# A change to a kernel

A Trainium2 kernel in raw Bass. Each change is traced through the code before it is run; then its result is given, and at the end why.

## The inputs

From the reference program:

~~~python
D_MODEL = 1024
BATCH = 1
SEQ = 512
DEPTH = 4
N_MIXERS = 3
EXPAND = 2
D_INNER = EXPAND * D_MODEL
POOL_WINDOWS = (2, 4, 8, 16)
N_POOL_GROUPS = len(POOL_WINDOWS)
POOL_GROUP = D_INNER // N_POOL_GROUPS
CONV_WIDTH = 3
N_HEADS = 16
QK_NOPE_DIM = 128
QK_ROPE_DIM = 64
V_HEAD_DIM = D_INNER // N_HEADS
Q_LORA_RANK = 384
KV_LORA_RANK = 256
MLA_IN_DIM = Q_LORA_RANK + KV_LORA_RANK + QK_ROPE_DIM + D_INNER
ATTN_SCALE = (QK_NOPE_DIM + QK_ROPE_DIM) ** -0.5
ROPE_BASE = 10000.0
Q_BLOCK = 128
NORM_EPS = 1e-6
MAX_POS_OFFSET = 1024
N_POOL = (DEPTH + 2) // 3
N_CONV = (DEPTH + 1) // 3
N_MLA = DEPTH // 3
DEPTH_2 = 1
HEAD_DIM = 64
SWA_HEADS = 4
SWA_KV_HEADS = 2
SWA_WINDOW = 128
SWA_BLOCK = 128
MOBA_HEADS = 4
MOBA_BLOCK = 256
MOBA_TOPK = 3
MOBA_QCHUNK = 64
DN_HEADS = 4
DN_HEAD_DIM = 128
DN_CONV = 4
DN_CHUNK = 64
D_FF = 2816
FFN_CONV = 3
NEG_INF = -1e30
SWA_Q = SWA_HEADS * HEAD_DIM
SWA_KV = SWA_KV_HEADS * HEAD_DIM
MOBA_W = MOBA_HEADS * HEAD_DIM
def setup_inputs(seed=0):
    out = dict(first_inputs(seed))
    for name, value in second_inputs(seed + 1).items():
        if name != "x":
            out[name + "_2"] = value
    return out
def setup_inputs(seed=0):
    import zlib
    import numpy as np
    out = dict(_drawn_inputs(seed))
    spreads = {}
    factors = {'mla_norm': 8.0,
     'mla_q_norm': 8.0,
     'mla_kv_norm': 8.0,
     'swa_sinks_2': 64.0,
     'ffn_conv_b_2': 3.436}
    for name, (base, spread) in spreads.items():
        noise = np.random.default_rng([zlib.crc32(name.encode()), seed]).standard_normal(out[name].shape)
        drawn = base * np.exp(spread * noise) if base else spread * noise
        out[name] = __import__('jax').numpy.asarray(drawn.astype(out[name].dtype))
    for name, factor in factors.items():
        out[name] = (out[name] * factor).astype(out[name].dtype)
    return out
~~~

## The kernel

This version passes the check below. Parts that the changes do not touch are left out, as marked.

~~~python
import concourse.bass as bass
import concourse.mybir as mybir
from contextlib import ExitStack
F32 = mybir.dt.float32
F32R = mybir.dt.float32r
I32 = mybir.dt.int32
ALU = mybir.AluOpType
ACT = mybir.ActivationFunctionType
AX = mybir.AxisListType
P = 128
S = 512
D = 1024
DI = 2048
DT = D // P
IT = DI // P
FF = 2816
FT = FF // P
WINDOWS = (2, 4, 8, 16)
PAD = 16
CONV = 3
SCALE = (128 + 64) ** -0.5
# ... lines 22 to 27 stand in the diff
SLOPES_SWA, SLOPES_MOBA = SLOPES[0::2], SLOPES[1::2]
FAR = 1e32
RING = 4
BANKS = 4
PHASES = ("pool0", "conv", "mla", "pool1", "final", "mixer", "ffn")
# ... lines 33 to 55 left out
class Count:
    def __init__(self, start=0):
        self.n, self.i, self.per = start, None, 0
    def up(self, by=1):
        self.n += by
        return self.now()
    def now(self, ahead=0):
        return self.n + ahead if self.i is None else self.i * self.per + (self.n + ahead)
# ... lines 64 to 82 left out
def mixer_steps():
# ... lines 84 to 102 left out
    def attend(k):
        if 1 <= k <= PAIRS:
            dve.append(("nr", k - 1))
        if k < PAIRS:
            pe.append(("s", k))
            dve.append(("mx", k))
            act.append(("ex", k))
    def turn(k):
        if 1 <= k <= PAIRS:
            pe.append(("t", k - 1))
            act.append(("pc", k - 1))
    def values(k):
        if 2 <= k:
# ... lines 116 to 124 stand in the diff
        dve += [("st", c)] if c < CHUNKS - 1 else []
        if c % 2:
            act += [("osq", c // 2)]
        values(2 * c)
        attend(2 * c + 1)
# ... lines 130 to 141 left out
class Rolled:
    def __init__(self, eng, times, pers):
        self.times, self.pers, self.loop = times, pers, eng.Fori(0, times)
    def __enter__(self):
        i = self.loop.__enter__()
        for c, per in self.pers.items():
            c.enter(i, per)
        return i
    def __exit__(self, *a):
        self.loop.__exit__(*a)
        if a[0] is None:
            for c in self.pers:
                c.leave(self.times)
# ... lines 155 to 161 left out
def program(nc, x_in, stream, params_in, consts_in, consts2_in, pos_in, out, phases):
    ctx = ExitStack()
    with ctx:
        def sb(name, shape, dt=F32, on=ctx):
            return on.enter_context(nc.sbuf_tensor(name, shape, dt))
        def sem(name):
            return ctx.enter_context(nc.semaphore(name))
# ... lines 169 to 182 left out
        xh = sb("xh", [P, DT, S], F32R)
        xl = sb("xl", [P, DT, S], F32R)
        w_stage = sb("w_stage", [P, RING, S])
        w_hi = sb("w_hi", [P, RING, S], F32R)
        w_lo = sb("w_lo", [P, RING, S], F32R)
# ... lines 188 to 190 left out
        rstd = sb("rstd", [P, S])
# ... lines 192 to 214 left out
        yg = sb("yg", [P, 2, S], F32, zone)
# ... lines 216 to 268 left out
        cols = sb("cols", [P, 4, 68], F32, over)
# ... lines 270 to 278 left out
        proj = ctx.enter_context(nc.psum_tensor("proj", [P, BANKS, S], F32))
        aux = ctx.enter_context(nc.psum_tensor("aux", [P, 4, S], F32))
# ... lines 281 to 284 left out
        stage_free = sem("stage_free")
        hi_done = sem("hi_done")
        slot_free = sem("slot_free")
        taken = sem("taken")
        sq_done = sem("sq_done")
        xh_done = sem("xh_done")
        xl_done = sem("xl_done")
# ... lines 292 to 294 left out
        prod_done = sem("prod_done")
        ah_done = sem("ah_done")
        al_done = sem("al_done")
        silu_done = sem("silu_done")
        gate_done = sem("gate_done")
# ... lines 300 to 345 left out
        def par(name, f):
            at = f + PARAMS[name]
            return params[:, bass.ds(at, 1)]
# ... lines 349 to 352 left out
        units = n_units(phases)
        assert units % RING in (0, 2)
        @block.sync
        def _(sp):
# ... lines 357 to 366 left out
            if phases[-1] == "ffn":
                done = x_updates(phases)
                for h in range(4):
                    sp.wait_ge(x_done, DT * done - DT + 2 * h + 2)
                    sp.dma_start(out[:, 2 * h:2 * h + 2, :], x[:, 2 * h:2 * h + 2, :]).then_inc(stored, 16)
                sp.wait_ge(stored, 64)
            else:
                sp.wait_ge(x_done, DT * x_updates(phases) + 1)
# ... lines 375 to 377 left out
        def _(pool):
            pool.memset(ones[:, :], 1.0).then_inc(stage_free, RING)
            def lo(i, s):
                pool.wait_ge(hi_done, i * RING + (s + 1))
                pool.tensor_tensor(w_lo[:, s, :], w_stage[:, s, :], w_hi[:, s, :].bitcast(F32),
                                   ALU.subtract).then_inc(stage_free, 1)
# ... lines 384 to 389 left out
        def _(pe):
            unit, tile = Count(), Count()
            al = Count()
            squares = Count()
            def products(bank, blocks, rhs, first_wait=None, hold=False):
                if bank is None:
                    o = aux[:, 0, :]
                else:
                    o = proj[:, bank, :]
                    pe.wait_ge(taken, tile.now(1))
                for b in range(blocks):
                    if b % 4 == 0:
                        pe.wait_ge(stage_free, unit.now(1 + RING))
                        slot = unit.n % RING
                    if first_wait is not None:
                        first_wait(b)
                    cols = slice(b % 4 * P, b % 4 * P + P)
                    hi, lo = rhs(b)
                    pe.matmul(o, w_hi[:, slot, cols], hi, start=(b == 0), stop=False)
                    pe.matmul(o, w_hi[:, slot, cols], lo, start=False, stop=False)
                    mm = pe.matmul(o, w_lo[:, slot, cols], hi, start=False, stop=(b == blocks - 1))
                    if (b % 4 == 3 or b == blocks - 1) and not hold:
                        mm.then_inc(slot_free, 1)
                        unit.up()
                if bank is not None:
                    tile.up()
            def of_x(k):
# ... lines 417 to 427 stand in the diff
                for t in range(tiles % 4):
                    products(tile.n % BANKS, 8, of_x)
            def project_out(k_tiles, per_tile, al_first):
                with Rolled(pe, DT // 4, {unit: 4 * per_tile, tile: 4}):
                    for t in range(4):
                        products(tile.n % BANKS, k_tiles, of_act, (lambda k: pe.wait_ge(al_done, al_first + k + 1)) if t == 0 else None)
            x_norms = [-1 if phases[0] == "final" else 0]
            def stats():
# ... lines 436 to 446 stand in the diff
                pe.wait_ge(norm_done, 2)
                pe.matmul(aux[:, 1, :], ones[:, :], sum_kv[:, :], start=True, stop=True).then_inc(stat_done, 1)
                with Rolled(pe, 2, {unit: 8, tile: 4}):
                    for t in range(4):
                        products(tile.n % BANKS, 8, of_x)
# ... lines 452 to 455 left out
                def kv_tokens():
                    pe.wait_ge(taken, tile.now(1))
                    bank, slot = tile.n % BANKS, unit.n % RING
                    for blk in range(4):
                        toks = slice(blk * P, blk * P + P)
                        o = proj[:, bank, toks]
                        for k in range(2):
                            cols = slice((2 + k) * P, (3 + k) * P)
                            pe.matmul(o, lat_h[:, 3 + k, toks], w_hi[:, slot, cols], start=(k == 0), stop=False)
                            pe.matmul(o, lat_l[:, 3 + k, toks], w_hi[:, slot, cols], start=False, stop=False)
                            mm = pe.matmul(o, lat_h[:, 3 + k, toks], w_lo[:, slot, cols], start=False, stop=(k == 1))
                    mm.then_inc(slot_free, 1)
# ... lines 468 to 473 left out
                def scores(b, qb):
                    w = (qb + 1) * P
                    pe.wait_ge(exp_done, ex.now(1))
# ... lines 477 to 480 left out
                def turn(qb):
                    pe.wait_ge(probs_done, tr.now(1))
                    pe.wait_ge(pt_done, tr.now(1))
                    tr.up()
                    at = qb * (qb + 1) // 2
                    for kb in range(qb + 1):
                        mm = pe.transpose(aux[:, 3, kb * P:kb * P + P], pr[:, at + kb, :], con("ident", P))
                    mm.then_inc(turned, 1)
                def head(b, nxt, z):
# ... lines 490 to 501 left out
                    if z:
                        pe.wait_ge(og_done, heads.now())
# ... lines 504 to 508 left out
                    if z:
                        pe.wait_ge(z_taken, z_tiles.now(1))
                    pe.wait_ge(pt_done, tr.now(1))
                    for qb in range(4):
                        for kb in range(qb + 1):
                            mm = pe.matmul(aux[:, 0, qb * P:qb * P + P], vt[:, b, kb * P:kb * P + P],
                                           pt[:, qb * (qb + 1) // 2 + kb, :], start=(kb == 0), stop=(kb == qb))
# ... lines 516 to 522 stand in the diff
                q_up(); q_up(); k_up(); kv_tokens()
                first_scores(0)
                with Rolled(pe, 7, {unit: 8, tile: 8, ex: 8, tr: 8, z_tiles: 1, heads: 2}):
                    head(0, True, False)
                    head(1, True, True)
# ... lines 528 to 535 left out
            def per_block(h, b, stationary, moving, turn=False):
                for blk in range(4):
                    o = blocks_of(head_bank(h, b))[:, blk, :]
                    if turn:
                        mm = pe.transpose(o, moving(blk), con("ident", P))
                    else:
                        mm = pe.matmul(o, stationary(blk), moving(blk), start=True, stop=True)
# ... lines 543 to 546 left out
            def delta_products():
# ... lines 548 to 558 left out
                for blk in range(4):
                    mm = pe.transpose(head_bank(0, 0)[:, blk * 68:blk * 68 + 68], rows[0:68, blk * P:blk * P + P],
# ... lines 561 to 563 left out
                for h in HEADS:
                    if h == 0:
                        pe.wait_ge(mix_dve, DVE_STEP["cols"])
# ... lines 567 to 590 left out
            def inverse():
# ... lines 592 to 597 left out
                for l in range(1, LEVELS):
# ... lines 599 to 605 left out
                    for h in HEADS:
                        pe.wait_ge(mix_act, ACT_STEP[f"yc{l}", h])
                        mm = per_block(h, 0, lambda blk: y_mat[:, h, blk, :], lambda blk: xt[:, h, blk, :])
                        if l < LEVELS - 1:
                            mm = per_block(h, 1, lambda blk: xt[:, h, blk, :], lambda blk: y_mat[:, h, blk, :])
# ... lines 611 to 615 left out
            def chunk(c):
# ... lines 617 to 620 left out
                for h in HEADS:
                    o = banks(0)[r:r + CHUNK, h * P:h * P + P]
                    mm = pe.matmul(o, xt[:, h, blk, r:r + CHUNK], vbeta[:, h, blk, :], start=(h == 0), stop=(c == 0),
                                   skip_group_check=True)
                    if c:
                        mm = pe.matmul(o, vf[:, h, toks], state[:, h, :], start=False, stop=True,
# ... lines 627 to 635 left out
                for h in HEADS:
                    mm = pe.matmul(banks(1)[:, h * CHUNK:h * CHUNK + CHUNK], vnew[r:r + CHUNK, h * P:h * P + P],
# ... lines 638 to 640 left out
                if c < CHUNKS - 1:
                    for h in HEADS:
                        mm = pe.matmul(banks(0)[:, h * P:h * P + P], kdec[r:r + CHUNK, h, blk, :],
# ... lines 644 to 646 left out
            def attend(k):
                if k < PAIRS:
                    tl, qb, first, w = pair_of(k)
                    if k >= 2:
                        pe.wait_ge(mix_act, ACT_STEP["ex", k - 2])
                    for t in range(2):
                        head = 2 * (tl % 2) + t
                        if tl < 2:
                            part = slice(64 * (head // 2), 64 * (head // 2) + 64)
                            q, keys, dist, slope = a_q[part, head % 2, :], a_kv[part, 0, :], CONSTS2["dist_swa"] + 2 * P, head
                        else:
                            part = slice(64 * t, 64 * t + 64)
                            q, keys, dist, slope = b_q[part, tl - 2, :], b_k[part, tl - 2, :], CONSTS2["dist"] + 4 * P, 4 + head
                        o = pair_scores(k)[:, t, :]
                        pe.matmul(o, q[:, qb * P:qb * P + P], keys[:, first:first + w], start=True, stop=False)
                        mm = pe.matmul(o, slope_ident[:, slope, :], consts2[:, dist - w:dist], start=False, stop=True)
                    made(mm, ("s", k))
            def turn(k):
                if 1 <= k <= PAIRS:
# ... lines 666 to 670 left out
                    for t in range(2):
                        for kb_ in range(w // P):
                            mm = pe.transpose(banks(2 + t)[:, kb_ * P:kb_ * P + P],
                                              probs[:, k % 2, t, kb_ * P:kb_ * P + P], con("ident", P))
                    made(mm, ("t", k))
            def values(k):
# ... lines 677 to 682 left out
                for t in range(2):
                    head = 2 * (tl % 2) + t
                    at = 64 * (head // 2) if tl < 2 else P + 64 * head
                    for kb_ in range(w // P):
                        mm = pe.matmul(banks(1)[64 * t:64 * t + 64, 2 * P:3 * P],
# ... lines 688 to 691 left out
            def hybrid_mixer():
# ... lines 693 to 696 left out
                for blk in range(4):
                    if blk >= 2:
                        pe.wait_ge(mix_act, ACT_STEP["avc", blk - 2])
                    for i, v in enumerate((a_kv[:, 1, :], b_v[:, 0, :], b_v[:, 1, :])):
                        mm = pe.transpose(banks(4 * (blk % 2) + 1)[:, i * P:i * P + P], v[:, blk * P:blk * P + P], con("ident", P))
# ... lines 702 to 704 left out
                for c in range(CHUNKS):
# ... lines 706 to 710 left out
                    if c % 2:
                        pe.wait_ge(mix_act, max(ACT_STEP["osq", c // 2], ACT_STEP["mc", 2 * c - 2]))
                        for h in HEADS:
                            col = 3 * P + 4 * (c // 2) + h
                            mm = pe.matmul(banks(1)[:, col:col + 1], osq[:, c // 2 % 2, h, :], ones[:, 0:1],
# ... lines 716 to 723 left out
                for blk in range(4):
                    mm = pe.transpose(banks(0)[0:4, blk * P:blk * P + P], rc[:, blk * 4:blk * 4 + 4], con("ident", P))
# ... lines 726 to 733 left out
            for n, ph in enumerate(phases):
                if ph.startswith("pool"):
                    project_in(IT)
                    with Rolled(pe, 4, {unit: 12, tile: 8}) as g:
                        for t in range(4):
                            products(tile.n % BANKS, 8, of_x)
                        for t in range(4):
                            products(tile.n % BANKS, 4, lambda c: (act_h[:, g * 4 + (4 + c), :], act_l[:, g * 4 + (4 + c), :]),
                                     (lambda c: pe.wait_ge(al_done, al.n + IT)) if t == 0 else None)
# ... lines 743 to 767 left out
        def _(act):
            unit, tile = Count(), Count()
            sqs, hs, stds, als, prods, silus, gates, xs = (Count() for _ in range(8))
            def his(n):
                for _ in range(n):
                    u = unit.n
                    pair = (u // 2) % 2
                    value = 16 * (u // RING + 1)
                    if unit.i is not None:
                        value = unit.i * (unit.per // RING * 16) + value
                    act.wait_ge(loaded[pair], value)
                    act.wait_ge(slot_free, unit.now(1))
                    act.activation(w_hi[:, u % RING, :], w_stage[:, u % RING, :], ACT.Copy).then_inc(hi_done, 1)
                    unit.up()
            def square(of):
                if sqs.n > 1:
                    act.wait_ge(ssum_done, sqs.now() - 1)
                act.activation(sq[:, sqs.n % 2, :], of, ACT.Square).then_inc(sq_done, 1)
                sqs.up()
            def residual_tile(f, gain):
                square(x[:, f, :])
                if gain:
                    act.activation(xh[:, f, :], x[:, f, :], ACT.Identity, scale=par(gain, f)).then_inc(xh_done, 1)
                    hs.up()
            def deviation():
# ... lines 793 to 807 stand in the diff
                    act.wait_ge(x_done, xs.up())
                    residual_tile(f, gain)
                deviation()
            def operand(slot, wait, value):
                act.wait_ge(wait, value)
                act.activation(act_h[:, slot, :], prod[:, :], ACT.Copy).then_inc(ah_done, 1)
            def latent_attention(gain):
                act.dma_start(pos_i[:, :], pos_in).then_inc(pos_loaded, 16)
                for t in range(5):
                    his(2)
                    if t == 3:
                        act.wait_ge(angle_done, 1)
                        act.activation(cs[:, :], angle[:, :], ACT.Sin).then_inc(cs_done, 1)
                    act.wait_ge(taken, tile.up() + BANKS)
                    square(lat[:, t, :])
                his(2)
                tile.up()
                his(2)
                for bank, n in ((0, 384), (1, 256)):
# ... lines 827 to 830 left out
                    act.activation(std[:, :], aux[:, bank, :], ACT.Sqrt, bias=con("eps"), scale=1.0 / n).then_inc(std_done, 1)
# ... lines 832 to 838 left out
                for t in range(8):
                    if t >= 4:
                        his(2)
                    act.wait_ge(taken, tile.up() + BANKS)
                    act.activation(zs[:, t, :], zs[:, t, :], ACT.Silu).then_inc(silu_done, 1)
# ... lines 844 to 852 left out
                def head(nxt, z):
# ... lines 854 to 862 left out
                    if z is not None:
                        his(2)
                        act.wait_ge(z_taken, zts.up() + 1)
                        act.activation(zs[:, z, :], zs[:, z, :], ACT.Silu).then_inc(silu_done, 1)
# ... lines 867 to 878 left out
                for k in range(IT):
                    if k == 0:
                        act.wait_ge(og_done, IT)
                    act.activation(act_h[:, k, :], og[:, k, :], ACT.Copy).then_inc(ah_done, 1)
            def hybrid_mixer():
                act.dma_start(consts2[:, :], consts2_in).then_inc(consts2_loaded, 16)
                ins = Count()
                def conv_tile(n, to, square_to=None):
                    act.wait_ge(conv_done, n + 1)
                    act.activation(to, cy[:, n % 2, :], ACT.Silu).then_inc(heads_in, 1)
                    ins.up()
                    if square_to is not None:
                        act.wait_ge(heads_in, ins.now())
                        act.activation(square_to, to, ACT.Square).then_inc(heads_in, 1)
                        ins.up()
                for i in range(8):
                    his(2)
                    tile.up()
                    conv_tile(i, kf[:, i, :] if i < 4 else qf[:, i - 4, :], squares8[:, i, :])
                his(2)
                tile.up()
                for i in range(4):
                    his(2)
                    tile.up()
                    conv_tile(8 + i, vf[:, i, :])
# ... lines 904 to 924 left out
                for h in HEADS:
                    act.wait_ge(taken, tile.now() - 5 + h + BANKS)
                    made(act.activation(zc[:, h, :], zc[:, h, :], ACT.Silu), ("zs", h))
                act.wait_ge(mix_dve, DVE_STEP["cols"])
# ... lines 929 to 967 left out
                def attend(k):
                    if k < PAIRS:
                        tl, qb, first, w = pair_of(k)
                        act.wait_ge(mix_dve, DVE_STEP["mx", k])
                        for t in range(2):
                            e = act.activation(probs[:, k % 2, t, 0:w], pair_scores(k)[:, t, :], ACT.Exp,
                                               bias=soft[:, k % 2, 0, t:t + 1], accum_out=soft[:, k % 2, 1, t:t + 1])
                        if tl < 2:
                            e = act.activation(soft[:, k % 2, 2, :], soft[:, k % 2, 2, :], ACT.Exp)
                        made(e, ("ex", k))
                def turn(k):
                    if 1 <= k <= PAIRS:
# ... lines 980 to 982 left out
                        made(act.activation(probs_t[:, k % 2, :, 0:w], proj[:, 2:4, 0:w], ACT.Copy), ("pc", k))
                def values(k):
                    if k < 2:
                        return
                    k -= 2
                    tl, qb = k // 4, k % 4
# ... lines 989 to 998 stand in the diff
                                        banks(1)[:, 0:4 * CHUNK].rearrange("p (h k) -> p h k", k=CHUNK), ACT.Copy), ("oc", c))
                    if c % 2:
                        toks = slice(c // 2 * P, c // 2 * P + P)
                        made(act.activation(osq[:, c // 2 % 2, :, :], mixed[:, 4:8, toks], ACT.Square), ("osq", c // 2))
                    values(2 * c)
                    attend(2 * c + 1)
# ... lines 1005 to 1018 left out
            for f in range(DT):
                act.wait_ge(x_loaded[f // 2], 16)
                residual_tile(f, phases[0] != "final" and NORM_OF[phases[0]])
                if f == 3:
                    his(2)
                if f == 6:
                    his(2)
            deviation()
            for n, ph in enumerate(phases):
                nxt = NORM_OF[phases[n + 1]] if split_after(n) else None
                if ph.startswith("pool"):
                    with Rolled(act, 4, {unit: 8, tile: 4, prods: 4}) as g:
                        for t in range(4):
                            his(2)
                            tile.up()
                            operand(g * 4 + (4 + t), prod_done, prods.up())
                    with Rolled(act, 4, {unit: 12, tile: 8, silus: 4}) as g:
                        for t in range(4):
                            his(2)
                            act.wait_ge(taken, tile.up() + BANKS)
                            act.activation(z4[:, t, :], z4[:, t, :], ACT.Silu).then_inc(silu_done, 1)
                            silus.up()
                        for t in range(4):
                            his(1)
                            operand(g * 4 + t, taken, tile.up() + BANKS)
                    out_tiles(4, nxt)
                if ph == "conv":
                    with Rolled(act, IT, {unit: 8, tile: 4, silus: 1, prods: 1}) as f:
                        for t in range(4):
                            his(2)
                            tile.up()
                        act.wait_ge(taken, tile.now() + BANKS)
                        act.activation(zb[:, :], zb[:, :], ACT.Silu).then_inc(silu_done, 1)
                        silus.up()
                        operand(f, prod_done, prods.up())
                    out_tiles(4, nxt)
                if ph == "mla":
                    latent_attention(nxt)
                    out_tiles(4, nxt)
                if ph == "final":
# ... lines 1059 to 1065 stand in the diff
                    with Rolled(act, FT // 2, {unit: 8, tile: 4, gates: 2, silus: 2, prods: 2}) as i:
                        for t in range(2):
                            his(4)
                            tile.up(2)
                            act.wait_ge(gate_done, gates.up())
# ... lines 1071 to 1077 stand in the diff
            sqs, hs, stds, prods, als, silus, gates, xs = (Count() for _ in range(8))
            def link(ins):
                ins.then_inc(dve_step, 1)
                dve.wait_ge(dve_step, step.up())
            def bank(n_units):
                unit.up(n_units)
                dve.wait_ge(slot_free, unit.now() + RING)
                return proj[:, tile.n % BANKS, :]
            def take(ins):
                ins.then_inc(taken, 1)
                dve.wait_ge(taken, tile.up() + BANKS)
            def add_square():
                dve.wait_ge(sq_done, sqs.up())
                dve.tensor_tensor(ssum[:, :], ssum[:, :], sq[:, (sqs.n - 1) % 2, :], ALU.add).then_inc(ssum_done, 1)
                dve.wait_ge(ssum_done, sqs.now())
            def residual_tile(f, gain):
                add_square()
                if gain:
                    dve.wait_ge(xh_done, hs.up())
                    dve.scalar_tensor_tensor(xl[:, f, :], x[:, f, :], par(gain, f), xh[:, f, :].bitcast(F32),
                                             ALU.mult, ALU.subtract).then_inc(xl_done, 1)
            def deviation():
                stds.up()
# ... lines 1101 to 1122 stand in the diff
                        residual_tile(f - 1, gain)
                if gain:
                    residual_tile(DT - 1, gain)
                if gain:
                    deviation()
            def rest(slot):
                als.up()
                dve.wait_ge(ah_done, als.now())
                dve.tensor_tensor(act_l[:, slot, :], prod[:, :], act_h[:, slot, :].bitcast(F32),
                                  ALU.subtract).then_inc(al_done, 1)
                dve.wait_ge(al_done, als.now())
# ... lines 1134 to 1143 left out
            def latent_attention():
                for t in range(5):
                    take(dve.tensor_tensor(lat[:, t, :], bank(2), rstd[:, :], ALU.mult))
                    dve.wait_ge(sq_done, sqs.up())
                    total = ssum if t < 3 else sum_kv
                    if t == 3:
                        dve.tensor_copy(total[:, :], sq[:, (sqs.n - 1) % 2, :]).then_inc(ssum_done, 1)
                    else:
                        dve.tensor_tensor(total[:, :], total[:, :], sq[:, (sqs.n - 1) % 2, :], ALU.add).then_inc(ssum_done, 1)
                    dve.wait_ge(ssum_done, sqs.now())
# ... lines 1154 to 1267 left out
            def hybrid_mixer():
# ... lines 1269 to 1272 left out
                def conv_tile(n, f):
# ... lines 1274 to 1278 left out
                    for k in (1, 2, 3):
                        ins = dve.scalar_tensor_tensor(y_, cpad[:, k:k + S], par("dn_conv", f + 12 * k), y_, ALU.mult, ALU.add)
# ... lines 1281 to 1330 left out
                made(dve.tensor_copy(cols[:, :, :], head_bank(0, 0)[:, 0:4 * 68].rearrange("p (b k) -> p b k", k=68)), "cols")
# ... lines 1332 to 1344 left out
                for h in HEADS:
                    dve.wait_ge(mix_pe, PE_STEP["bg", h])
                    for blk in range(4):
                        ins = dve.scalar_tensor_tensor(decay_of(h)[:, blk, :], head_bank(h, 0)[:, blk * P:blk * P + P],
# ... lines 1349 to 1395 left out
                def attend(k):
                    if 1 <= k <= PAIRS:
                        n = k - 1
                        tl, qb, first, w = pair_of(n)
                        sums = soft[:, n % 2, 1, :]
                        dve.wait_ge(mix_act, ACT_STEP["ex", n])
                        if tl < 2:
                            link(dve.tensor_tensor(sums, sums, soft[:, n % 2, 2, :], ALU.add))
                        link(dve.reciprocal(sums, sums))
                        for t in range(2):
                            ins = dve.tensor_scalar(probs[:, n % 2, t, 0:w], probs[:, n % 2, t, 0:w], sums[:, t:t + 1], None, ALU.mult)
                        made(ins, ("nr", n))
                    if k < PAIRS:
                        tl, qb, first, w = pair_of(k)
                        nmax, rest_of = soft[:, k % 2, 0, :], soft[:, k % 2, 2, :]
                        dve.wait_ge(mix_pe, PE_STEP["s", k])
                        link(dve.tensor_reduce(nmax, pair_scores(k), AX.X, ALU.max))
                        if tl < 2:
                            sinks = params[:, PARAMS["sinks"] + 2 * tl:PARAMS["sinks"] + 2 * tl + 2]
                            link(dve.tensor_tensor(nmax, nmax, sinks, ALU.max))
                            link(dve.tensor_scalar(nmax, nmax, -1.0, None, ALU.mult))
                            made(dve.tensor_tensor(rest_of, nmax, sinks, ALU.add), ("mx", k))
                        else:
                            made(dve.tensor_scalar(nmax, nmax, -1.0, None, ALU.mult), ("mx", k))
                for c in range(CHUNKS):
                    attend(2 * c)
                    if c < CHUNKS - 1:
                        dve.wait_ge(mix_pe, PE_STEP["su", c])
                        for h in HEADS:
                            if c:
                                ins = dve.scalar_tensor_tensor(state[:, h, :], state[:, h, :], egl[:, h, c:c + 1],
# ... lines 1427 to 1435 left out
                def lo_of_mixed(k):
                    als.up()
                    dve.wait_ge(ah_done, als.now())
# ... lines 1439 to 1454 left out
            dve.memset(ssum[:, :], 0.0).then_inc(taken, BANKS)
            dve.memset(std[:, :], 0.0).then_inc(slot_free, RING)
            dve.wait_ge(taken, BANKS)
            dve.wait_ge(slot_free, RING)
            dve.memset(rstd[:, :], 0.0).then_inc(ready, 1)
            dve.wait_ge(ready, 1)
            for f in range(DT):
                residual_tile(f, phases[0] != "final" and NORM_OF[phases[0]])
# ... lines 1463 to 1468 stand in the diff
                        for t in range(4):
                            u = upad[:, t % 2, :]
                            take(dve.tensor_tensor(u[:, PAD:PAD + S], bank(2), rstd[:, :], ALU.mult))
                            link(dve.tensor_tensor_scan(wsum[:, :], u[:, PAD:PAD + S], u[:, PAD - w:PAD - w + S],
                                                        0.0, ALU.add, ALU.subtract))
                            link(dve.tensor_tensor(wsum[:, 0:PAD], wsum[:, 0:PAD], con("poolfix", PAD, PAD * g),
                                                   ALU.mult))
                            dve.scalar_tensor_tensor(prod[:, :], wsum[:, :], 1.0 / w, u[:, PAD:PAD + S],
                                                     ALU.mult, ALU.subtract).then_inc(prod_done, 1)
                            dve.wait_ge(prod_done, prods.up())
                            rest(4 + 4 * g + t)
                    with Rolled(dve, 4, {unit: 12, tile: 8, silus: 4, als: 4}) as g:
                        for t in range(4):
                            take(dve.tensor_tensor(z4[:, t, :], bank(2), rstd[:, :], ALU.mult))
                        for t in range(4):
                            b = bank(1)
                            dve.wait_ge(silu_done, silus.up())
# ... lines 1486 to 1489 left out
                if ph == "conv":
                    link(dve.memset(qpad[:, 0:2], 0.0))
                    with Rolled(dve, IT, {unit: 8, tile: 4, silus: 1, als: 1, prods: 1, step: 5}) as f:
# ... lines 1493 to 1502 left out
                        dve.wait_ge(silu_done, silus.up())
                        dve.tensor_tensor(prod[:, :], yb[:, :], zb[:, :], ALU.mult).then_inc(prod_done, 1)
                        dve.wait_ge(prod_done, prods.up())
# ... lines 1506 to 1510 left out
                if ph == "final":
                    for f in range(DT):
                        dve.scalar_tensor_tensor(x[:, f, :], x[:, f, :], par("final_norm", f), rstd[:, :],
                                                 ALU.mult, ALU.mult).then_inc(x_done, 1)
                        dve.wait_ge(x_done, xs.up())
                        if f:
                            residual_tile(f - 1, nxt)
                    residual_tile(DT - 1, nxt)
# ... lines 1519 to 1526 stand in the diff
                        take(dve.tensor_tensor(gpad[:, t, 2:2 + S], bank(2), rstd[:, :], ALU.mult))
                        link(dve.tensor_scalar(yg[:, t, :], gpad[:, t, 0:S], par("ffn_conv_w", f),
                                               par("ffn_conv_b", f), ALU.mult, ALU.add))
                        link(dve.scalar_tensor_tensor(yg[:, t, :], gpad[:, t, 1:1 + S], par("ffn_conv_w", f + 2 * FT),
                                                      yg[:, t, :], ALU.mult, ALU.add))
                        return dve.scalar_tensor_tensor(yg[:, t, :], gpad[:, t, 2:2 + S],
                                                        par("ffn_conv_w", f + 4 * FT), yg[:, t, :], ALU.mult, ALU.add)
                    with Rolled(dve, FT // 2, {unit: 8, tile: 4, gates: 2, silus: 2, prods: 2, als: 2, step: 10}) as i:
                        for t in range(2):
                            f = i * 2 + t
                            conv3(0, f, t).then_inc(gate_done, 1)
                            gates.up()
                            link(conv3(1, f + FT, t))
                            dve.wait_ge(silu_done, silus.up())
# ... lines 1541 to 1548 stand in the diff
           "final": "final_norm", "mixer": "mix_pre", "ffn": "ffn_pre"}
def weight_blocks(a, phase):
    import numpy as np
    out = []
    def tile(w, cols, pad=None):
# ... lines 1554 to 1605 left out
    if phase == "mixer":
# ... lines 1607 to 1625 left out
        for f in range(DT):
            tile(a["w_out_2"][0], f * P)
    if phase == "ffn":
        for f in range(FT):
            tile(a["w_up_2"][0], f * P)
# ... lines 1631 to 1636 stand in the diff
    blocks = [b for ph in phases for b in weight_blocks(a, ph)]
    blocks += [np.zeros((P, P), np.float32)] * (4 * n_units(phases) - len(blocks))
    w = np.stack(blocks).reshape(-1, 8, P, P)
    stream = np.ascontiguousarray(w.transpose(0, 2, 1, 3)).reshape(-1, P, 8 * P)
    params = np.zeros((P, NPARAMS), np.float32)
# ... lines 1642 to 1697 left out
~~~

## The check

Each version is built for the chip and then run in the instruction-level simulator with its race detector on. The run must end, and the outputs must be finite and agree with the reference within bounds. A version can fail by a data race, a semaphore race, a deadlock, NaN or inf, wrong values, a read of memory that it has not written, or a refusal by the build. The simulator fills memory that was never written with NaN and refuses most reads of bytes that still belong to an earlier tile. The race detector takes semaphore waits and drains, with what follows from them, as order. Queue order serves between TensorE's matmuls and transposes, except in the row-tile case below; on another engine it does not order a compute instruction's write after an earlier compute instruction's read, whatever the distance. It also counts as data races, when nothing orders them, two engines on one PSUM bank and 32-partition quadrant, reads included; two matmuls from different row tiles of one tiling mode into one bank and quadrant; and two Pool instructions in which different Q7 cores both read or both write the same 16 partitions, the cores being counted from each operand's start partition. A wait on an engine's compute instruction covers its earlier compute instructions. Most reads of SBUF or PSUM bytes last written under another tensor's name are refused, padding included.

## Change 1, to the kernel above

~~~diff
--- before.py
+++ after.py
@@ -22,6 +22,7 @@
 EPS = 1e-6
 TWO_PI = 6.283185307179586
 TWO_PI_PARTS = (6.28125, 0.0019350051879882812, 3.0199159795074593e-07)
+TOGETHER = 3
 LEVELS = 6
 CHUNK = 64
 SLOPES = [2.0 ** -(i + 1) for i in range(8)]
@@ -116,9 +117,9 @@
             pe.append(("pv", k - 2))
             act.append(("mc", k - 2))
     for c in range(CHUNKS):
+        act += [("vn", c)]
         attend(2 * c)
         pe += [("nv", c)]
-        act += [("vn", c)]
         turn(2 * c)
         pe += [("o", c)] + ([("su", c)] if c < CHUNKS - 1 else [])
         act += [("oc", c)]
@@ -417,11 +418,26 @@
                 return xh[:, k, :], xl[:, k, :]
             def of_act(k):
                 return act_h[:, k, :], act_l[:, k, :]
+            def first_tiles():
+                pe.wait_ge(taken, tile.now(TOGETHER))
+                for k in range(DT):
+                    pe.wait_ge(xl_done, 8 * x_norms[0] + k + 1)
+                    for t in range(TOGETHER):
+                        b = k * TOGETHER + t
+                        if b % 4 == 0:
+                            pe.wait_ge(stage_free, unit.now(1 + RING))
+                        o, slot, cols = proj[:, (tile.n + t) % BANKS, :], unit.n % RING, slice(b % 4 * P, b % 4 * P + P)
+                        pe.matmul(o, w_hi[:, slot, cols], xh[:, k, :], start=(k == 0), stop=False)
+                        pe.matmul(o, w_hi[:, slot, cols], xl[:, k, :], start=False, stop=False)
+                        mm = pe.matmul(o, w_lo[:, slot, cols], xh[:, k, :], start=False, stop=(k == DT - 1))
+                        if b % 4 == 3:
+                            mm.then_inc(slot_free, 1)
+                            unit.up()
+                tile.up(TOGETHER)
+                stats()
             def project_in(tiles):
-                products(tile.n % BANKS, 8, of_x, lambda k: pe.wait_ge(xl_done, 8 * x_norms[0] + k + 1))
-                stats()
-                for t in range(3):
-                    products(tile.n % BANKS, 8, of_x)
+                first_tiles()
+                products(tile.n % BANKS, 8, of_x)
                 with Rolled(pe, tiles // 4 - 1, {unit: 8, tile: 4}):
                     for t in range(4):
                         products(tile.n % BANKS, 8, of_x)
@@ -436,11 +452,9 @@
                 pe.wait_ge(ssum_done, squares.up(DT))
                 pe.matmul(aux[:, 0, :], ones[:, :], ssum[:, :], start=True, stop=True).then_inc(stat_done, 1)
             def latent_attention():
-                for t in range(6):
-                    products(tile.n % BANKS, 8, of_x,
-                             (lambda k: pe.wait_ge(xl_done, 8 * x_norms[0] + k + 1)) if t == 0 else None)
-                    if t == 0:
-                        stats()
+                first_tiles()
+                for t in range(3):
+                    products(tile.n % BANKS, 8, of_x)
                 squares.up(5)
                 pe.wait_ge(norm_done, 1)
                 pe.matmul(aux[:, 0, :], ones[:, :], ssum[:, :], start=True, stop=True).then_inc(stat_done, 1)
@@ -516,7 +530,7 @@
                     mm.then_inc(heads_done, 1)
                     heads.up()
                 def first_scores(b):
-                    pe.wait_ge(taken, tile.now() + BANKS)
+                    pe.wait_ge(taken, tile.now(-1) + BANKS)
                     scores(b, 0)
                     scores(b, 1)
                 ex, tr, z_tiles, heads = Count(), Count(), Count(), Count()
@@ -793,15 +807,20 @@
                 stds.up()
                 act.wait_ge(stat_done, stds.n)
                 act.activation(std[:, :], aux[:, 0, :], ACT.Sqrt, bias=con("eps"), scale=1.0 / D).then_inc(std_done, 1)
-            def out_tiles(per_tile, gain, of=x):
+            def out_tiles(per_tile, gain):
                 with Rolled(act, DT // 4, {unit: 4 * per_tile, tile: 4, sqs: 4, hs: 4 if gain else 0}) as i:
                     for t in range(4):
                         his(per_tile)
                         act.wait_ge(taken, tile.up() + BANKS)
-                        if of is x:
-                            residual_tile(i * 4 + t, gain)
-                        else:
-                            square(of[:, i * 4 + t, :])
+                        residual_tile(i * 4 + t, gain)
+                deviation()
+            def out_tiles_of_y(per_tile):
+                with Rolled(act, DT // 4, {unit: 4 * per_tile, tile: 4, sqs: 4}):
+                    for t in range(4):
+                        his(per_tile)
+                        act.wait_ge(slot_free, unit.now())
+                        square(proj[:, tile.n % BANKS, :])
+                        tile.up()
                 deviation()
             def updated_tiles(gain):
                 for f in range(DT):
@@ -989,10 +1008,10 @@
                     act.wait_ge(mix_pe, PE_STEP["pv", k])
                     made(act.activation(mixed[:, tl, qb * P:qb * P + P], banks(1)[:, 2 * P:3 * P], ACT.Copy), ("mc", k))
                 for c in range(CHUNKS):
-                    attend(2 * c)
                     r = CHUNK * (c % 2)
                     act.wait_ge(mix_pe, PE_STEP["nv", c])
                     made(act.activation(vnew[r:r + CHUNK, :], banks(0)[r:r + CHUNK, :], ACT.Copy), ("vn", c))
+                    attend(2 * c)
                     turn(2 * c)
                     act.wait_ge(mix_pe, PE_STEP["o", c])
                     made(act.activation(mixed[:, 4:8, c * CHUNK:c * CHUNK + CHUNK],
@@ -1059,7 +1078,7 @@
                     updated_tiles(nxt)
                 if ph == "mixer":
                     hybrid_mixer()
-                    out_tiles(2, None, of=y)
+                    out_tiles_of_y(2)
                     if nxt:
                         updated_tiles(nxt)
                 if ph == "ffn":
@@ -1071,7 +1090,7 @@
                             act.activation(yg[:, 0, :], yg[:, 0, :], ACT.Gelu_apprx_tanh).then_inc(silu_done, 1)
                             silus.up()
                             operand(i * 2 + t, prod_done, prods.up())
-                    out_tiles(6, None, of=y)
+                    out_tiles_of_y(6)
         @block.vector
         def _(dve):
             unit, tile, step = Count(), Count(), Count()
@@ -1101,22 +1120,23 @@
                 dve.wait_ge(std_done, stds.n)
                 link(dve.reciprocal(rstd[:, :], std[:, :]))
                 link(dve.memset(ssum[:, :], 0.0))
-            def out_tiles(per_tile, gain, of=x):
+            def out_tiles(per_tile, gain):
                 with Rolled(dve, DT // 4, {unit: 4 * per_tile, tile: 4, sqs: 4, hs: 4 if gain else 0}) as i:
                     for t in range(4):
                         f = i * 4 + t
+                        take(dve.tensor_tensor(x[:, f, :], bank(per_tile), x[:, f, :], ALU.add))
+                        residual_tile(f, gain)
+                deviation()
+            def out_tiles_of_y(per_tile, post):
+                with Rolled(dve, DT // 4, {unit: 4 * per_tile, tile: 4, sqs: 4}) as i:
+                    for t in range(4):
                         b = bank(per_tile)
-                        if of is x:
-                            take(dve.tensor_tensor(x[:, f, :], b, x[:, f, :], ALU.add))
-                            residual_tile(f, gain)
-                        else:
-                            take(dve.tensor_copy(of[:, f, :], b))
-                            add_square()
+                        add_square()
+                        take(dve.tensor_scalar(y[:, i * 4 + t, :], b, par(post, i * 4 + t), None, ALU.mult))
                 deviation()
-            def add_normed(post, gain):
+            def add_normed(gain):
                 for f in range(DT):
-                    link(dve.scalar_tensor_tensor(y[:, f, :], y[:, f, :], par(post, f), rstd[:, :],
-                                                  ALU.mult, ALU.mult))
+                    link(dve.tensor_tensor(y[:, f, :], y[:, f, :], rstd[:, :], ALU.mult))
                     dve.tensor_tensor(x[:, f, :], x[:, f, :], y[:, f, :], ALU.add).then_inc(x_done, 1)
                     dve.wait_ge(x_done, xs.up())
                     if gain and f:
@@ -1463,6 +1483,8 @@
             deviation()
             for n, ph in enumerate(phases):
                 nxt = NORM_OF[phases[n + 1]] if split_after(n) else None
+                if ph != "final":
+                    dve.wait_ge(slot_free, unit.now() + RING + TOGETHER * 2)
                 if ph.startswith("pool"):
                     link(dve.memset(upad[:, :, 0:PAD], 0.0))
                     for g, w in enumerate(WINDOWS):
@@ -1519,8 +1541,8 @@
                     deviation()
                 if ph == "mixer":
                     hybrid_mixer()
-                    out_tiles(2, None, of=y)
-                    add_normed("mix_post", nxt)
+                    out_tiles_of_y(2, "mix_post")
+                    add_normed(nxt)
                 if ph == "ffn":
                     link(dve.memset(gpad[:, :, 0:2], 0.0))
                     def conv3(t, f, n):
@@ -1541,8 +1563,8 @@
                             dve.tensor_tensor(prod[:, :], yg[:, 0, :], yg[:, 1, :], ALU.mult).then_inc(prod_done, 1)
                             dve.wait_ge(prod_done, prods.up())
                             rest(f)
-                    out_tiles(6, None, of=y)
-                    add_normed("ffn_post", None)
+                    out_tiles_of_y(6, "ffn_post")
+                    add_normed(None)
             if phases[-1] != "ffn":
                 dve.memset(ssum[:, :], 0.0).then_inc(x_done, 1)
 NORM_OF = {"pool0": "pool_norm0", "pool1": "pool_norm1", "conv": "conv_norm", "mla": "mla_norm",
@@ -1631,6 +1653,8 @@
             tile(a["w_up_2"][0], FF + f * P)
         for f in range(DT):
             tile(a["w_down_2"][0], f * P)
+    if out:
+        out[:TOGETHER * DT] = [out[i * DT + k] for k in range(DT) for i in range(TOGETHER)]
     return out
 def pack(a, phases):
     import numpy as np
~~~

### Trace

1. Hunks in order.
- Constants: TOGETHER = 3.
- mixer_steps: ("vn", c) is listed before attend(2c) in the ScalarE order.
- TensorE: first_tiles interleaves three tiles over three proj banks and calls stats() last; project_in and latent_attention use it.
- first_scores: the `taken` wait drops by one.
- ScalarE out_tiles is split; out_tiles_of_y squares straight from a proj bank after a `slot_free` wait.
- ScalarE chunk loop: vn moves before attend(2c).
- ScalarE mixer and ffn call out_tiles_of_y.
- VectorE out_tiles is split; the post gain moves into the evacuation to y; add_normed becomes a tensor_tensor.
- VectorE phase start: a new wait on `slot_free`.
- VectorE mixer and ffn calls change accordingly.
- weight_blocks: the first 24 blocks are permuted.

2. Weight order. `out[i * DT + k] for k in range(DT) for i in range(TOGETHER)` places tile t, block k at position 3k + t. TensorE uses `b = k * TOGETHER + t`, with `unit.n % RING` and `b % 4` as the address. The last block is b = 23, which is 6 units of 4 blocks. 24 blocks were 6 units before as well, so totals match. The guard `if out:` covers a phase that gives no blocks. The data order agrees.

3. Banks. `pe.wait_ge(taken, tile.now(TOGETHER))`: the VectorE memset puts `taken` at 4, and tile n needs n + 1, so three tiles from n need n + 3. For n = 0 the wait is for 3 and passes. Each of the three groups lies in its own bank, with start at k = 0 and stop at k = 7. The Trainium skill's PSUM page limits what a first matmul clears to the bank that it writes, so interleaving across banks does not disturb the other sums.

4. Can the ring supply six units before stats()? `his` converts one unit per trip: `act.wait_ge(slot_free, unit.now(1))`, then an activation with `.then_inc(hi_done, 1)`. `slot_free` starts at 4 from the VectorE std memset, so units 0 to 3 convert without any consumption. Pool's `lo` waits `hi_done >= i * RING + (s + 1)` and then increments `stage_free`, which its ones memset started at 4.

The ScalarE prologue for the first phase is printed:
- f = 3: `his(2)`, units 0 and 1, hi_done 2.
- f = 6: `his(2)`, units 2 and 3, hi_done 4.
- then `deviation()`, before any phase code.

So after the prologue hi_done = 4 and `stage_free` can reach 4 + 4 = 8 and no further until ScalarE converts unit 4.

5. TensorE in first_tiles, first phase, unit.n = 0:
- b = 0 (k 0, t 0): `stage_free >= unit.now(1 + RING)` = 5. Passes after unit 0.
- b = 3 (k 1, t 0): `slot_free` goes to 5, unit.n = 1.
- b = 4 (k 1, t 1): needs 6, passes.
- b = 8 (k 2, t 2): needs 7, passes; unit.n = 2.
- b = 12 (k 4, t 0): needs 8, passes; unit.n = 3.
- b = 15 (k 5, t 0): `slot_free` goes to 8, unit.n = 4.
- b = 16 (k 5, t 1): needs 4 + 5 = 9. Only 8 is available.

TensorE therefore stands at b = 16 until unit 4 has been converted and its low part made. The xl_done waits up to k = 5 are met by the VectorE prologue, since residual_tile needs only squares and xh.

6. Does ScalarE convert unit 4? Its next instruction after the prologue is in deviation: `stds.up()`, then `act.wait_ge(stat_done, stds.n)` with stds.n = 1. The whole of deviation is in the hunk, and it contains no `his`. The first increment of `stat_done` is in stats(): `pe.matmul(aux[:, 0, :], ...).then_inc(stat_done, 1)`. stats() now follows the entire k loop of first_tiles, behind b = 16. The other printed increment, the sum_kv one, is later still on TensorE.

The cycle is: ScalarE waits on `stat_done` 1; TensorE waits on `stage_free` 9 before it can issue that matmul; Pool waits on `hi_done` 5; `hi_done` 5 comes only from ScalarE after the wait. Nothing breaks it.

7. Did the earlier order avoid this? Its first products call used 8 blocks, units 0 and 1, then stats(). That asked for `stage_free` 6 at most, within the 4 converted units. Now six units are demanded before the statistic while the prologue supplies four. The difference is a change in dependency, not in timing. Queue depth cannot help: the TensorE page's reorder window only pulls weight loads ahead and leaves matmuls in program order.

8. VectorE side. After its prologue, deviation waits `std_done`, which ScalarE cannot give, so VectorE stops too. Its new wait, `unit.now() + RING + TOGETHER * 2` = 10 in the first phase, is never reached. Sync waits for x_done. All engines stand still. Any first phase that starts with first_tiles has this; the mixer and ffn entry lines on TensorE are left out, but pool0, conv through project_in and mla suffice.

9. Remaining places, briefly. In out_tiles_of_y ScalarE runs four units ahead, so `slot_free >= unit.now()` after `his(per_tile)` equals the end of the tile's last unit with the initial 4 counted. The VectorE read follows add_square, which waits for `sq_done`, so the two engines do not meet on one bank there. The following TensorE write waits for `taken`, which VectorE raises after that. The new tensor_scalar has one PSUM tensor input and a [P, 1] SBUF scalar, which is legal.

10. The vn move: ScalarE waits for ("nv", c) before ("ex", 2c). TensorE issues s(2c) before nv(c), and s(2c) waits only for ex(2c - 2), from an earlier trip, so no cycle appears in the printed part. mixer_steps lists the same order as the ScalarE code. For first_scores, `tile.now(-1) + BANKS` asks for one tile fewer; the bank that scores writes is in left-out lines, so that point stays open.

11. Weighing. The cycle of steps 5 and 6 is met in the first phase on every schedule, before any of the other changed places runs. The open point on first_scores is only possible and comes much later. The forecast is a deadlock: TensorE held at block 16 of first_tiles, ScalarE held in deviation.

Verdict before the run: it deadlocks (chance of passing: 3 in 100).

### Result

The version deadlocked.

~~~text
DeadlockException: Deadlock detected!
simulate(): machine quiescent with 44 timeline(s) still parked — deadlock:
  core 0 I-109: parked on SemWait { wait: SyncWait { sync_type: semaphore, id: 109, ant_name: Some("hi_done"), wait_mode: sem_ge_reg, wait_value: None, wait_reg: Some("Pool_tmp_106") }, receive_overhead_ns: 35 }
  core 0 I-12206: parked on SemWait { wait: SyncWait { sync_type: semaphore, id: 108, ant_name: Some("stage_free"), wait_mode: sem_ge_reg, wait_value: None, wait_reg: Some("SP_tmp_63") }, receive_overhead_ns: 0 }
  core 0 I-191: parked on SemWait { wait: SyncWait { sync_type: semaphore, id: 108, ant_name: Some("stage_free"), wait_mode: sem_ge_imm, wait_value: Some(9), wait_reg: None }, receive_overhead_ns: 29 }
~~~

## Trying a fix

Steps 5 and 6 found it. I-191, `stage_free` 9, is TensorE at b = 16; I-109, `hi_done`, is Pool; I-12206 is Sync's load. `TOGETHER = 3` demands six units before `stats()`. Two tiles need the four already supplied; supplying six would shift every ScalarE `his` count.

~~~diff
--- before.py
+++ after.py
@@ -23,5 +23,5 @@
 TWO_PI = 6.283185307179586
 TWO_PI_PARTS = (6.28125, 0.0019350051879882812, 3.0199159795074593e-07)
-TOGETHER = 3
+TOGETHER = 2
 LEVELS = 6
 CHUNK = 64
@@ -438,5 +438,6 @@
             def project_in(tiles):
                 first_tiles()
-                products(tile.n % BANKS, 8, of_x)
+                for t in range(4 - TOGETHER):
+                    products(tile.n % BANKS, 8, of_x)
                 with Rolled(pe, tiles // 4 - 1, {unit: 8, tile: 4}):
                     for t in range(4):
@@ -454,5 +455,5 @@
             def latent_attention():
                 first_tiles()
-                for t in range(3):
+                for t in range(6 - TOGETHER):
                     products(tile.n % BANKS, 8, of_x)
                 squares.up(5)
~~~

With 16 blocks the last wait is `stage_free` 8, which the prologue's four units meet, and later phases keep the same lead. Packing and VectorE's entry wait follow `TOGETHER`; the tile totals stay 4 and 6. The deadlock should be gone. What remains is a second fault behind it: the lower `taken` wait in `first_scores` and the moved `vn` copy both touch left-out lines, so a race there is possible but less likely than a pass. Chance of passing: 82 in 100.

The patched version passed the check.

The run confirms that two tiles fit the four units of lead, in the simulator only, not on a chip. The patch cures the cycle and gives up the third interleaved tile. The try's "would shift every ScalarE `his` count" is false: in `mla`, whose first `his(2)` stands in a plain Python loop, moving that call ahead of the `stat_done` wait leaves the later ones alone. In the pool and conv phases it stands in a `Rolled` body, so the first trip would have to be split off. "Sync's load" guesses at left-out lines. No printed place needs the same mending.

## Why change 1 failed

A signal that a producer awaits must not stand behind more ring units than it has already made. The rule comes from the code's waits and increments. Before the change, the first tile asked for `stage_free` 6 at most ahead of `stats()`, so the prologue's units protected these lines. A chip would hang too: the Trainium skill's page on debugging hangs names unsatisfiable semaphore waits as a cause, and no timing breaks this one.

The trace in hindsight. The forecast was right, by the real cause; steps 4 to 6 decided it. Step 8 is false in one particular: it has Sync waiting for x_done, while the message shows SP parked on `stage_free`, a wait that stands in left-out lines. Step 6 calls the sum_kv matmul the other printed increment of `stat_done`, but latent_attention prints one more, after its `norm_done` 1 wait; it too comes later on TensorE. Neither slip touches the cycle.

Step 10's `first_scores` doubt rested on left-out lines, and the deadlocked run does not settle it. The patched version keeps the lowered `taken` wait and passes, so the check accepts it there. The same holds for the moved vn and the bank squares of steps 9 and 10, though no run tested any of them alone. Step 8 rightly left the mixer and ffn entries open, since those lines are left out.

To carry over. When a change makes a consumer take more ring units before it issues a signal, count the units that the producer has made before it waits for that signal, and compare the two.
